# A change to a kernel

A Trainium2 kernel in raw Bass. Each change is traced through the code before it is run; then its result is given, and at the end why.

## The inputs

From the reference program:

~~~python
D_MODEL = 2048
BATCH = 1
SEQ = 256
DEPTH = 2
DEC_BATCH = 8
DEC_SEQ = 4
PAST_LEN = 1024
PAGE_SIZE = 128
D_MIX = 2 * D_MODEL
SSD_WIDTH = D_MIX // 2
SSD_HEAD_DIM = 64
SSD_HEADS = SSD_WIDTH // SSD_HEAD_DIM
SSD_GROUPS = 4
SSD_STATE = 128
SSD_CONV = 4
SSD_CHUNK = 128
SSD_CONV_CH = SSD_WIDTH + 2 * SSD_GROUPS * SSD_STATE
ATT_WIDTH = D_MIX // 4
HEAD_DIM = 64
N_Q_HEADS = ATT_WIDTH // HEAD_DIM
N_KV_HEADS = 4
Q_PER_KV = N_Q_HEADS // N_KV_HEADS
WINDOW = 128
ATT_BLOCK = 128
ROPE_THETA = 10000.0
W_BUF = min(WINDOW, PAST_LEN)
SC_WIDTH = D_MIX // 4
SC_CONV = 3
PLE_DIM = 256
EPS = 1e-6
IN_SIZES = (SSD_WIDTH, SSD_CONV_CH, SSD_HEADS,
            ATT_WIDTH, N_KV_HEADS * HEAD_DIM, N_KV_HEADS * HEAD_DIM, ATT_WIDTH,
            SC_WIDTH, SC_WIDTH, SC_WIDTH, SC_WIDTH)
N_IN = sum(IN_SIZES)
kernel_name = "hybrid_ssd_swa_shortconv_step"
_drawn_inputs = setup_inputs
def setup_inputs(seed: int = 0) -> dict:
    key = jax.random.key(seed)
    ks = jax.random.split(key, 24)
    f32 = jnp.float32
    nrm = lambda k, shape, scale: jax.random.normal(k, shape, f32) * scale
    dt0 = jnp.exp(jax.random.uniform(ks[16], (DEPTH, SSD_HEADS), f32, math.log(1e-3), math.log(1e-1)))
    return {
        "x_prompt": nrm(ks[0], (BATCH, SEQ, D_MODEL), 1.0),
        "x_sample": nrm(ks[1], (DEC_BATCH, DEC_SEQ, D_MODEL), 1.0),
        "p_prompt": nrm(ks[2], (DEPTH, BATCH, SEQ, PLE_DIM), 1.0),
        "p_sample": nrm(ks[3], (DEPTH, DEC_BATCH, DEC_SEQ, PLE_DIM), 1.0),
        "state_ssd_conv": nrm(ks[4], (DEPTH, DEC_BATCH, SSD_CONV - 1, SSD_CONV_CH), 1.0),
        "state_ssm": nrm(ks[5], (DEPTH, DEC_BATCH, SSD_HEADS, SSD_HEAD_DIM, SSD_STATE), 0.1),
        "cache_k": nrm(ks[6], (DEPTH, DEC_BATCH, W_BUF, N_KV_HEADS, HEAD_DIM), 1.0),
        "cache_v": nrm(ks[7], (DEPTH, DEC_BATCH, W_BUF, N_KV_HEADS, HEAD_DIM), 1.0),
        "state_sc_conv": nrm(ks[8], (DEPTH, DEC_BATCH, SC_CONV - 1, SC_WIDTH), 1.0),
        "w_in": nrm(ks[9], (DEPTH, D_MODEL, N_IN), D_MODEL ** -0.5),
        "w_out": nrm(ks[10], (DEPTH, D_MIX, D_MODEL), D_MIX ** -0.5),
        "norm_pre": 1.0 + nrm(ks[11], (DEPTH, D_MODEL), 0.02),
        "norm_post": 1.0 + nrm(ks[12], (DEPTH, D_MODEL), 0.02),
        "ssd_conv_w": nrm(ks[13], (DEPTH, SSD_CONV, SSD_CONV_CH), SSD_CONV ** -0.5),
        "ssd_conv_b": nrm(ks[14], (DEPTH, SSD_CONV_CH), 0.02),
        "ssd_a_log": jnp.log(jax.random.uniform(ks[15], (DEPTH, SSD_HEADS), f32, 1.0, 16.0)),
        "ssd_dt_bias": dt0 + jnp.log(-jnp.expm1(-dt0)),
        "ssd_d": 1.0 + nrm(ks[17], (DEPTH, SSD_HEADS), 0.02),
        "ssd_norm": 1.0 + nrm(ks[18], (DEPTH, SSD_WIDTH), 0.02),
        "attn_sinks": nrm(ks[19], (DEPTH, N_Q_HEADS), 0.5),
        "sc_conv_w": nrm(ks[20], (DEPTH, SC_CONV, SC_WIDTH), SC_CONV ** -0.5),
        "ple_proj": nrm(ks[21], (DEPTH, PLE_DIM, D_MODEL), PLE_DIM ** -0.5),
        "ple_gate": nrm(ks[22], (DEPTH, D_MODEL, D_MODEL), D_MODEL ** -0.5),
    }
def setup_inputs(seed=0):
    import zlib
    import numpy as np
    out = dict(_drawn_inputs(seed))
    spreads = {}
    factors = {'norm_post': 3.053, 'ssd_d': 4.681, 'ssd_norm': 2.895, 'attn_sinks': 25.593}
    for name, (base, spread) in spreads.items():
        noise = np.random.default_rng([zlib.crc32(name.encode()), seed]).standard_normal(out[name].shape)
        drawn = base * np.exp(spread * noise) if base else spread * noise
        out[name] = __import__('jax').numpy.asarray(drawn.astype(out[name].dtype))
    for name, factor in factors.items():
        out[name] = (out[name] * factor).astype(out[name].dtype)
    return out
~~~

## The kernel

This version passes the check below. Parts that the changes do not touch are left out, as marked.

~~~python
from contextlib import ExitStack
import concourse.bass as bass
from concourse import mybir
F32 = mybir.dt.float32
F32R = mybir.dt.float32r
ALU = mybir.AluOpType
ACT = mybir.ActivationFunctionType
AX = mybir.AxisListType
P = 128
DEPTH = 2
DM = 2048
KT = DM // P
# ... lines 13 to 15 left out
T = NPR + NSM
G = 4
HG = 8
HD = 64
NST = 128
GW = HG * HD
EPS = 1e-6
BLK = P
UNIT = KT * BLK
NEW_STATES = {19: ((0, "T1", 5), (1, "A0", 8)), 20: ((2, "A1", 7), (3, "T0", 6), (4, "T1", 6)),
              21: ((5, "A0", 9), (6, "A1", 8), (7, "T0", 7))}
PRE_U = 4
GRP_U = 22
OUT_U0 = PRE_U + G * GRP_U
# ... lines 30 to 36 left out
C_ID = 2 * T
C_TRI = C_ID + P
C_ONE = C_TRI + T
C_SEQ = C_ONE + P
C_EPS = C_SEQ + NB
NCONST = C_EPS + 2
NMASK = 3 * P + NB * P + NSM
G_CW, G_CB = 0, 24
# ... lines 45 to 52 left out
def hybrid_step(nc, wts, wdt, x0, p_t, npre, npost, gpar, dtpar, s0_t, kc_t, vc_t, cs_in, sc_in, consts, masks, resets,
                xs, kout, vout, kold, vold, conv_out, scv_out, ssm_p, ssm_s):
    ctx = ExitStack()
    with ctx:
        def sem(name):
            return ctx.enter_context(nc.semaphore(name))
        def sb(name, cols, dt=F32):
            return ctx.enter_context(nc.sbuf_tensor(name, [P, cols], dt))
# ... lines 61 to 63 left out
        HHI = sb("h_hi", KT * T, F32R)
        HLO = sb("h_lo", KT * T, F32R)
        YX = sb("y_or_x", 2 * KT * T)
        CST = sb("cst", NCONST)
        GP = sb("gpar_sb", NGP)
# ... lines 69 to 79 left out
        RS = sb("rs", T)
        RV = sb("rs_v", T)
        RA = sb("rs_a", T)
        SQ = sb("sq", T)
# ... lines 84 to 86 left out
        SQI = sb("sq_tile", T)
# ... lines 88 to 100 left out
        Z2 = cut(4 * T).rearrange("p (t n) -> p t n", n=T)
# ... lines 102 to 153 left out
        YHI = post.enter_context(nc.sbuf_tensor("yssd_hi", [P, KT * T], F32R))
        YLO = post.enter_context(nc.sbuf_tensor("yssd_lo", [P, KT * T], F32R))
# ... lines 156 to 158 left out
        DTRAW = YX[:, KT * T:KT * T + UNIT]
        PRAW = YX[:, KT * T:KT * T + 2 * T]
        COS, SIN = CST[:, C_COS:C_COS + T], CST[:, C_SIN:C_SIN + T]
        ID, ONES = CST[:, C_ID:C_ID + P], CST[:, C_ONE:C_ONE + P]
# ... lines 163 to 165 left out
        class Bank:
            def __init__(self, name, pre, grp, post_):
                self.t = ctx.enter_context(nc.psum_tensor(name, [P, 512], F32))
                self.full, self.free = sem(name + "_full"), sem(name + "_free")
                self.pre, self.grp, self.per = pre, grp, pre + G * grp + post_
            def in_pre(self, L, n):
                return L * self.per + (n + 1)
            def in_grp(self, L, g, n):
                return L * self.per + g * self.grp + (self.pre + n + 1)
            def in_post(self, L, n):
                return L * self.per + (self.pre + G * self.grp + n + 1)
        A0, A1 = Bank("a0", 0, 10, 0), Bank("a1", 0, 9, 0)
        YB, YO = Bank("yb", 0, 7, 0), Bank("yo", 0, 7, 0)
        T0, T1 = Bank("t0", 3, 8, 1), Bank("t1", 2, 8, 0)
        BANKS = {"A0": A0, "A1": A1, "T0": T0, "T1": T1}
        SIDE = [A0, A1, YB, YO, T0, T1]
        raw_landed = [sem(f"raw_landed{i}") for i in range(2)]
        hi_done, lo_done, lop_done = sem("hi_done"), sem("lo_done"), sem("lop_done")
        units_used, e_filled = sem("units_used"), sem("e_filled")
        bank_free = [sem(f"main_free{i}") for i in range(2)]
        const_in, layer_in, dtw_in, xres_in, p_in = (sem(n) for n in ("const_in", "layer_in", "dtw_in", "xres_in", "p_in"))
# ... lines 187 to 193 stand in the diff
        k_swapped, k_ready, v_ready, v_tok, k_stored, v_stored = (
            sem(n) for n in ("k_swapped", "k_ready", "v_ready", "v_tok", "k_stored", "v_stored"))
        old_copied = sem("old_copied")
        gp_in, att_in, msk_in, sin_in = sem("gp_in"), sem("att_in"), sem("msk_in"), sem("sin_in")
        st_in = [sem(f"st_in{i}") for i in range(4)]
        b3_ready, x3_hi, x3_ready = sem("b3_ready"), sem("x3_hi"), sem("x3_ready")
        q_swapped, q_ready, qsm_ready = sem("q_swapped"), sem("q_ready"), sem("qsm_ready")
        th_ready, th_used = sem("th_ready"), sem("th_used")
        att_max, att_exp, att_prob, smp_max, smp_exp, smp_prob = (
            sem(n) for n in ("att_max", "att_exp", "att_prob", "smp_max", "smp_exp", "smp_prob"))
        pt_ready, pts_ready, os_ready, att_done = (
            sem(n) for n in ("pt_ready", "pts_ready", "os_ready", "att_done"))
        tap_done, conv_sum, xc_ready, conv_saved, csout_stored = (
            sem(n) for n in ("tap_done", "conv_sum", "xc_ready", "conv_saved", "csout_stored"))
        tg_ready, bt_ready, bm_ready, xt_ready = (
            sem(n) for n in ("tg_ready", "bt_ready", "bm_ready", "xt_ready"))
        decay_ready, mh_ready, ea_ready, s0_ready, y_used, y_gated, y_sq = (
            sem(n) for n in ("decay_ready", "mh_ready", "ea_ready", "s0_ready", "y_used", "y_gated", "y_sq"))
        s1_ready, smp_state, s1_stored, state_stored, ssd_done = (
# ... lines 213 to 218 stand in the diff
        passed = {e: sem("passed_" + e) for e in ("pe", "dve", "pool")}
        def wait_alone(eng, name, s, v):
            eng.wait_ge(s, v)
            eng.sem_inc(passed[name], 1)
        def unit(L, k):
            return L * LAYER_U + k
# ... lines 225 to 230 left out
        def it(L, g, per=1, n=0):
            return L * (G * per) + g * per + (n + 1)
        def smp(ap, w=NS):
            return ap.rearrange("p (b t) -> p b t", t=w)
        def fsmp(ap, k):
# ... lines 236 to 256 stand in the diff
                sp.dma_start(DTP[0:32, 0:2], dtpar[L]).then_inc(layer_in, 16)
                sp.dma_start(RST[0:32, :], resets).then_inc(layer_in, 16)
                for k in (2, 3):
                    load_unit(unit(L, k), k % 2)
                with sp.Fori(0, G) as g:
                    for k in range(GRP_U):
                        load_unit(gunit(L, g, k), k % 2)
                        if k == 3:
                            sp.wait_ge(smp_state, it(L, g))
                            sp.wait_ge(y_sq, it(L, g))
                            sp.wait_ge(s1_stored, L * (G * 16) + g * 16 + 16)
# ... lines 268 to 277 left out
                        if k == 4:
                            sp.wait_ge(ssd_done, it(L, g))
# ... lines 280 to 283 left out
                        if 15 <= k < 19:
                            i = k - 15
                            if i == 0:
# ... lines 287 to 313 stand in the diff
            wait = pe.wait_ge
            def product(out, s, n, hi, lo, k, start, stop):
                w_hi, w_lo = WHI[s][:, n * BLK:(n + 1) * BLK], WLO[s][:, n * BLK:(n + 1) * BLK]
                x_hi_, x_lo_ = hi[:, k * T:(k + 1) * T], lo[:, k * T:(k + 1) * T]
                mm(out, w_hi, x_hi_, start=start, stop=False)
# ... lines 319 to 327 stand in the diff
                for k in range(KT):
                    last = product(MAIN[b][:, 0:T], b, k, HHI, HLO, k, k == 0, k == KT - 1)
                last.then_inc(units_used, 1)
            pe.sem_inc(units_used, 2)
            for b in bank_free:
                pe.sem_inc(b, 1)
            for bk in SIDE:
                pe.sem_inc(bk.free, 1)
            wait(const_in, 16)
            with pe.Fori(0, DEPTH) as L:
                wait(xsq_sum, L + 1)
                wait(T0.free, T0.in_pre(L, 0))
                mm(T0.t[:, 0:T], ONES, SQ[:, :], start=True, stop=True).then_inc(T0.full, 1)
                for k in range(PRE_U):
                    if k == 0:
                        wait_unit(unit(L, 0))
# ... lines 344 to 352 left out
                        for n in range(KT):
                            w, wl = YHI[:, n * BLK:(n + 1) * BLK], YLO[:, n * BLK:(n + 1) * BLK]
                            c0 = n * T
# ... lines 356 to 376 left out
                with pe.Fori(0, G) as g:
                    def use(bk, n):
                        wait(bk.free, bk.in_grp(L, g, n))
# ... lines 380 to 431 left out
                    for k in range(GRP_U):
# ... lines 433 to 496 left out
                        if k == 15:
                            wait(xt_ready, it(L, g, 3, 1))
                            wait(bt_ready, it(L, g))
                            use(T1, 4)
                            mm(T1.t[:, :], BT[:, 0, :], XW[:, 0, :], start=True, stop=True).then_inc(T1.full, 1)
# ... lines 502 to 508 left out
                                wait(xt_ready, it(L, g, 3, 2))
                                wait(s0_ready, it(L, g))
                            wait(st_in[k - 16], L * (G * 16) + g * 16 + 16)
                            y_pair(k - 16)
# ... lines 513 to 542 stand in the diff
                for m in range(2):
                    out_tile(unit(L, OUT_U0 + 2 * m), m, L * fb0 + (OUT_U0 // 2 + 1), True)
                with pe.Fori(1, KT // 2) as mp:
                    for m in range(2):
                        out_tile(L * LAYER_U + mp * 4 + (OUT_U0 + 2 * m), m, L * fb0 + mp + (OUT_U0 // 2 + 1), False)
                wait(p_hi, L + 1)
                wait(p_lo, L + 1)
                for s in range(2):
                    wait_unit(unit(L, PLE_U0 + s))
                    for m in range(8):
                        wait(bank_free[m % 2], L * fb0 + ((OUT_U0 + KT + 8 * s) // 2 + m // 2 + 1))
                        if s == 0 and m == 2:
                            wait(mix_added, L * KT + (KT + 2))
                            wait(T0.free, T0.in_post(L, 0))
                            mm(T0.t[:, 0:T], ONES, SQ[:, :], start=True, stop=True).then_inc(T0.full, 1)
                        product(MAIN[m % 2][:, 0:T], s, 2 * m, HHI, HLO, KT - 2, True, False)
                        product(MAIN[m % 2][:, 0:T], s, 2 * m + 1, HHI, HLO, KT - 1, False, True).then_inc(e_filled, 1)
                    pe.drain().then_inc(units_used, 1)
                for m in range(2):
                    wait_unit(unit(L, GATE_U0 + m))
# ... lines 563 to 569 left out
                with pe.Fori(1, KT // 2) as mp:
                    for m in range(2):
                        project(L * LAYER_U + mp * 2 + (GATE_U0 + m), m, L * fb0 + mp + ((OUT_U0 + 2 * KT) // 2 + 1))
        @block.scalar
        def _(act):
            fn = nc.scalar.activation
            def split_hi(u, s, h=None):
                act.wait_ge(units_used, u + 1)
                act.wait_ge(raw_landed[s], h)
                fn(WHI[s][:, :], RAW[s][:, :], ACT.Copy).then_inc(hi_done, 1)
# ... lines 580 to 584 left out
            def swap(dst, src):
                for a, b in ((0, 32), (32, 0), (64, 96), (96, 64)):
                    last = fn(dst[a:a + 32, :], src[b:b + 32, 0:T], ACT.Copy)
# ... lines 588 to 596 stand in the diff
            act.dma_start(xs[0], YX[:, 0:KT * T]).then_inc(x_slab0, 16)
            act.wait_ge(const_in, 16)
            act.sem_inc(state_stored, 16)
            act.sem_inc(s1_stored, 16)
            act.sem_inc(csout_stored, 16)
            act.sem_inc(scout_stored, 16)
# ... lines 603 to 613 stand in the diff
                for k in range(PRE_U):
                    act.wait_ge(units_used, used(unit(L, k)))
                    split_hi(unit(L, k + 2), k % 2, landed(L, k + 2))
                    if k < 2:
                        swap(KSW[:, k, :], MAIN[k % 2]).then_inc(k_swapped, 1)
                    else:
                        fn(VTT[:, k - 2, :], MAIN[k % 2][:, 0:T], ACT.Copy).then_inc(v_ready, 1)
                        act.drain().then_inc(bank_free[k % 2], 1)
                    if k == 0:
                        act.wait_ge(dt_abs, L + 1)
                        fn(DTE[0:32, :], DTU[0:32, :], ACT.Exp, scale=-1.0).then_inc(dt_exp, 1)
                        act.wait_ge(dt_u, L + 1)
                        fn(DTC[0:32, :], DTU[0:32, :], ACT.Ln).then_inc(dt_ln, 1)
                    if k == 1:
                        act.wait_ge(dt_ac, L + 1)
                        fn(W0[0:32, :], DTE[0:32, :], ACT.Exp, scale=-1.0).then_inc(dt_wexp, 1)
# ... lines 630 to 649 left out
                with act.Fori(0, G) as g:
# ... lines 651 to 669 left out
                    for k in range(GRP_U):
# ... lines 671 to 690 left out
                        if 8 <= k < 14:
# ... lines 692 to 702 left out
                            fn(s[:, :], f[:, 0:CW], ACT.Identity, scale=GP[:, G_CW + 4 * t:G_CW + 4 * t + 1],
                               bias=GP[:, G_CB + t:G_CB + t + 1]).then_inc(tap_done, 1)
# ... lines 705 to 755 left out
                        if k == 15:
                            act.wait_ge(T1.full, T1.in_grp(L, g, 4))
                            fn(S0, T1.t[:, :], ACT.Copy).then_inc(s0_ready, 1)
                            act.drain().then_inc(T1.free, 1)
# ... lines 760 to 762 left out
                        if k == 16:
                            act.wait_ge(xt_ready, it(L, g, 3, 2))
                            for q in (0, 2):
                                last = fn(X3[q * NSM:(q + 1) * NSM, :], XW[0:NSM, 2, :], ACT.Copy)
# ... lines 767 to 770 left out
                        if k == 20:
                            act.wait_ge(s1_ready, it(L, g))
                            act.dma_start(ssm_p[L, g], S1).then_inc(s1_stored, 16)
                    rsqrt(T1, T1.in_grp(L, g, 7), 1.0 / GW, C_EPS + 1)
                    act.wait_ge(smp_state, it(L, g) + 1)
                    act.dma_start(ssm_s[L, g], S0T).then_inc(state_stored, 16)
                    act.wait_ge(sc_saved, it(L, g, 2, 1) + 1)
# ... lines 778 to 790 stand in the diff
                        split_hi(L * LAYER_U + mp * 4 + (OUT_U0 + q + 2), q % 2,
                                 L * (LAYER_U // 2 * 16) + mp * 32 + ((OUT_U0 + q + 2) // 2 * 16 + 16))
                        if q % 2:
                            m = q // 2
                            act.wait_ge(units_used, L * LAYER_U + mp * 4 + used(OUT_U0 + 2 * m + 1))
                            act.wait_ge(mix_added, L * KT + mp * 2 + (m + 1))
                            fn(MIX[:, bass.ds((mp * 2 + m) * T, T)], MAIN[m][:, 0:T], ACT.Copy)
                            fn(MSQ[m][:, :], MAIN[m][:, 0:T], ACT.Square).then_inc(mix_sq, 1)
                            act.drain().then_inc(bank_free[m], 1)
                act.wait_ge(p_in, L * 16 + 16)
                fn(HHI[:, (KT - 2) * T:KT * T], PRAW, ACT.Copy).then_inc(p_hi, 1)
                lag = 10
                for m in range(KT + lag):
                    if m == 2:
                        rsqrt(T0, T0.in_post(L, 0), 1.0 / DM, C_EPS)
# ... lines 806 to 809 left out
                    if m < KT:
                        act.wait_ge(e_filled, L * KT + (m + 1))
                        c0 = (KT + m) * T
                        if m == 0:
                            act.wait_ge(p_lo, L + 1)
                        fn(YX[:, c0:c0 + T], MAIN[m % 2][:, 0:T], ACT.Copy, scale=0.5).then_inc(bank_free[m % 2], 1)
                    if m >= lag and m % 2 == 0:
                        c0 = (m - lag) * T
                        act.wait_ge(x_mid, L * (KT // 2) + ((m - lag) // 2 + 1))
                        fn(HHI[:, c0:c0 + 2 * T], YX[:, c0:c0 + 2 * T], ACT.Copy).then_inc(x_hi, 1)
                def square(m, n):
                    act.wait_ge(x_out, L * KT + n + (m + 1))
                    act.wait_ge(x_added, L * KT + n + (m + 1))
                    c0 = (KT - 2 + m) * T if isinstance(n, int) else bass.ds((n + m) * T, T)
                    src = YX[:, c0:c0 + T] if isinstance(n, int) else YX[:, c0]
                    fn(MSQ[m][:, :], src, ACT.Square).then_inc(x_sq, 1)
                with act.Fori(0, KT // 2 - 1) as mp:
                    for m in range(2):
                        act.wait_ge(units_used, L * LAYER_U + mp * 2 + used(GATE_U0 + m))
                        split_hi(L * LAYER_U + mp * 2 + (GATE_U0 + m + 2), m,
                                 L * (LAYER_U // 2 * 16) + mp * 16 + ((GATE_U0 + m + 2) // 2 * 16 + 16))
# ... lines 831 to 841 stand in the diff
            act.wait_ge(csout_stored, DEPTH * G * 16 + 16)
            act.wait_ge(scout_stored, DEPTH * G * 16 + 16)
            act.wait_ge(s1_stored, DEPTH * G * 16 + 16)
            act.wait_ge(state_stored, DEPTH * G * 16 + 16)
        @block.vector
        def _(dve):
            tt, ts, stt = nc.vector.tensor_tensor, nc.vector.tensor_scalar, nc.vector.scalar_tensor_tensor
            def lo(dst, raw, hi):
# ... lines 850 to 867 stand in the diff
                tt(swapped, swapped, SIN, ALU.mult)
                dve.drain()
# ... lines 870 to 875 stand in the diff
            dve.sem_inc(xc_ready, 2)
            dve.sem_inc(y_used, 1)
            dve.sem_inc(smp_state, 1)
            for f in FB:
                nc.vector.memset(f[:, 0:3], 0.0)
            for j in range(1, 4):
                dve.wait_ge(xsq_done, j + 1)
                tt(XSQ[:, 0:4 * T], XSQ[:, 0:4 * T], XSQ[:, 4 * j * T:4 * (j + 1) * T], ALU.add)
                dve.drain()
            tt(XSQ[:, 0:2 * T], XSQ[:, 0:2 * T], XSQ[:, 2 * T:4 * T], ALU.add)
            dve.drain()
            tt(SQ[:, :], XSQ[:, 0:T], XSQ[:, T:2 * T], ALU.add).then_inc(xsq_sum, 1)
            dve.wait_ge(const_in, 16)
            with dve.Fori(0, DEPTH) as L:
                split_lo(unit(L, 0), 0)
                rsqrt(T0, L * 6 + 1, 1.0 / DM, EPS)
                dve.wait_ge(layer_in, L * 64 + 64)
                for i in range(KT):
                    f = HF[i % 4]
                    if i >= 4:
                        dve.wait_ge(h_lo, L * KT + (i - 3))
                    stt(f, YX[:, i * T:(i + 1) * T], NRM[:, i:i + 1], RS[:, :], ALU.mult, ALU.mult).then_inc(h_scaled, 1)
                dve.wait_ge(dt_hi, L + 1)
                lo(YLO[:, 0:UNIT], DTRAW, YHI[:, 0:UNIT]).then_inc(dt_lo, 1)
                split_lo(unit(L, 1), 1)
                def step_sizes():
                    dve.wait_ge(T1.full, T1.in_pre(L, 0))
                    ts(DTR[0:32, :], T1.t[0:32, 0:T], DTP[0:32, 0:1], None, ALU.add).then_inc(T1.free, 1)
                    dve.drain()
                    stt(DTU[0:32, :], DTR[0:32, :], -1.0, DTR[0:32, :], ALU.mult, ALU.max).then_inc(dt_abs, 1)
                    dve.wait_ge(dt_exp, L + 1)
                    ts(DTU[0:32, :], DTE[0:32, :], 1.0, None, ALU.add).then_inc(dt_u, 1)
                    dve.drain()
                    ts(W0[0:32, :], DTU[0:32, :], -1.0, None, ALU.add)
# ... lines 910 to 936 left out
                with dve.Fori(0, G) as g:
# ... lines 938 to 978 left out
                    for k in range(GRP_U):
# ... lines 980 to 1107 left out
                        if k == 17:
                            dve.wait_ge(x3_hi, it(L, g))
                            lo(X3[NSM:2 * NSM, :], XW[0:NSM, 2, :], X3[0:NSM, :]).then_inc(x3_ready, 1)
                        if 16 <= k < 20:
                            gated_y(k - 16)
                        if k == 18:
                            dve.wait_ge(T0.full, T0.in_grp(L, g, 5))
                            dve.wait_ge(s1_stored, L * (G * 16) + g * 16 + 16)
# ... lines 1116 to 1118 left out
                            tt(S1, T0.t[:, :], S1, ALU.add).then_inc(T0.free, 1)
                            dve.drain().then_inc(s1_ready, 1)
                        if k >= 19:
                            for b_, name, n in NEW_STATES[k]:
                                bk = BANKS[name]
                                st = S0T[:, b_ * GW:(b_ + 1) * GW]
                                dve.wait_ge(bk.full, bk.in_grp(L, g, n))
                                stv = st.rearrange("p (h d) -> p h d", d=HD)
                                tt(stv, stv, DEC[:, :, 1 + b_:2 + b_].to_broadcast([P, HG, HD]), ALU.mult)
                                dve.drain()
                                tt(st, bk.t[:, :], st, ALU.add).then_inc(bk.free, 1)
                    dve.drain().then_inc(smp_state, 1)
                    rsqrt(T1, L * 6 + g + 2, 1.0 / GW, 4 * EPS)
# ... lines 1132 to 1149 stand in the diff
                    for i in (2 * j, 2 * j + 1):
                        mix = MIX[:, i * T:(i + 1) * T]
                        stt(mix, mix, NRM[:, KT + i:KT + i + 1], RS[:, :], ALU.mult, ALU.mult)
                    dve.drain()
                    x = YX[:, c0:c0 + 2 * T]
                    tt(x, x, MIX[:, c0:c0 + 2 * T], ALU.add).then_inc(x_mid, 1)
                split_lo(unit(L, GATE_U0 + 1), 1)
                def add_gated(mp, m):
                    dve.wait_ge(th_ready, L * 72 + mp * 2 + (56 + m + 1))
                    stt(RA[:, :], TH[m][:, 0:T], 1.0, YX[:, bass.ds((mp * 2 + KT + m) * T, T)], ALU.add, ALU.mult).then_inc(th_used, 1)
                    dve.drain().then_inc(bank_free[m], 1)
                    x = YX[:, bass.ds((mp * 2 + m) * T, T)]
                    tt(x, x, RA[:, :], ALU.add).then_inc(x_out, 1)
# ... lines 1163 to 1168 left out
                dve.drain().then_inc(x_most, 1)
                for m in range(2):
                    dve.wait_ge(th_ready, L * 72 + (70 + m + 1))
                    e0, x_0 = (2 * KT - 2 + m) * T, (KT - 2 + m) * T
                    stt(RA[:, :], TH[m][:, 0:T], 1.0, YX[:, e0:e0 + T], ALU.add, ALU.mult).then_inc(th_used, 1)
                    dve.drain().then_inc(bank_free[m], 1)
                    tt(YX[:, x_0:x_0 + T], YX[:, x_0:x_0 + T], RA[:, :], ALU.add).then_inc(x_out, 1)
                    last = dve.drain()
                last.then_inc(x_final, 1)
        @block.gpsimd
        def _(pool):
            tt = nc.gpsimd.tensor_tensor
            def lo(dst, raw, hi):
# ... lines 1182 to 1189 stand in the diff
            pool.sem_inc(mix_added, 2)
            pool.sem_inc(x_added, 2)
            pool.sem_inc(y_sq, 1)
            pool.wait_ge(const_in, 16)
            with pool.Fori(0, DEPTH) as L:
                split_lo(unit(L, 0), 0)
                for i in range(KT):
                    pool.wait_ge(h_hi, L * KT + (i + 1))
                    lo(HLO[:, i * T:(i + 1) * T], HF[i % 4], HHI[:, i * T:(i + 1) * T]).then_inc(h_lo, 1)
                split_lo(unit(L, 1), 1)
                for k in range(PRE_U):
# ... lines 1201 to 1206 stand in the diff
                            f = FB[t % 2]
                            if t == 0:
                                pool.wait_ge(csout_stored, L * (G * 16) + g * 16 + 16)
# ... lines 1210 to 1212 left out
                        if k == 13:
                            pool.wait_ge(b3_ready, it(L, g))
                            w = 3 * NSM
                            tt(BM3[0:w, :, :], B3[0:w, :].bitcast(F32).unsqueeze(1).to_broadcast([w, NB, P]),
                               CST[0:w, C_SEQ:C_SEQ + NB].unsqueeze(2).to_broadcast([w, NB, P]), ALU.mult).then_inc(bm_ready, 1)
                        if k in (6, 20):
                            i = k // 20
                            if i == 0:
                                pool.wait_ge(scout_stored, L * (G * 16) + g * 16 + 16)
# ... lines 1222 to 1240 stand in the diff
                with pool.Fori(0, KT // 2) as mp:
                    for q in range(4):
                        split_lo(L * LAYER_U + mp * 4 + (OUT_U0 + q + 2), q % 2)
                        if q % 2:
                            m = q // 2
                            pool.wait_ge(mix_sq, L * KT + mp * 2 + (m + 1))
                            tt(SQ[:, :], SQ[:, :], MSQ[m][:, :], ALU.add).then_inc(mix_added, 1)
                            pool.drain()
                split_lo(unit(L, GATE_U0), 0)
                for j in range(KT // 2):
                    pool.wait_ge(x_hi, L * (KT // 2) + (j + 1))
                    c0, c1 = 2 * j * T, 2 * (j + 1) * T
                    lo(HLO[:, c0:c1], YX[:, c0:c1], HHI[:, c0:c1]).then_inc(x_lo, 1)
                split_lo(unit(L, GATE_U0 + 1), 1)
                wait_alone(pool, "pool", T0.full, T0.in_post(L, 0))
# ... lines 1256 to 1274 left out
def shape_constants():
# ... lines 1276 to 1278 left out
    inv = np.exp(f(-np.log(10000.0)) * np.arange(half, dtype=f) * f(2.0 / HD))
# ... lines 1280 to 1396 left out
    sp = o["ssm_p"].reshape(D, G, NST, HG, HD).transpose(0, 1, 3, 4, 2).reshape(D, 1, 32, HD, NST)
# ... lines 1398 to 1401 left out
~~~

## The check

Each version is built for the chip and then run in the instruction-level simulator with its race detector on. The run must end, and the outputs must be finite and agree with the reference within bounds. A version can fail by a data race, a semaphore race, a deadlock, NaN or inf, wrong values, a read of memory that it has not written, or a refusal by the build. The simulator fills memory that was never written with NaN and refuses most reads of bytes that still belong to an earlier tile. The race detector takes semaphore waits and drains, with what follows from them, as order. Queue order serves between TensorE's matmuls and transposes, except in the row-tile case below; on another engine it does not order a compute instruction's write after an earlier compute instruction's read, whatever the distance. It also counts as data races, when nothing orders them, two engines on one PSUM bank and 32-partition quadrant, reads included; two matmuls from different row tiles of one tiling mode into one bank and quadrant; and two Pool instructions in which different Q7 cores both read or both write the same 16 partitions, the cores being counted from each operand's start partition. A wait on an engine's compute instruction covers its earlier compute instructions. Most reads of SBUF or PSUM bytes last written under another tensor's name are refused, padding included.

## Change 1, to the kernel above

~~~diff
--- before.py
+++ after.py
@@ -187,7 +187,7 @@
         x_first, x_most, x_final, x_stored, x_slab0 = (sem(n) for n in ("x_first", "x_most", "x_final", "x_stored", "x_slab0"))
         x_out, x_sq, x_added = sem("x_out"), sem("x_sq"), sem("x_added")
         xsq_done, xsq_sum, h_scaled, h_hi, h_lo = (sem(n) for n in ("xsq_done", "xsq_sum", "h_scaled", "h_hi", "h_lo"))
-        norm_ln = sem("norm_ln")
+        norm_read, norm_ln = sem("norm_read"), sem("norm_ln")
         dt_hi, dt_lo = sem("dt_hi"), sem("dt_lo")
         dt_abs, dt_exp, dt_u, dt_ln, dt_ac, dt_wexp, dt_ready, tok_ready = (
             sem(n) for n in ("dt_abs", "dt_exp", "dt_u", "dt_ln", "dt_ac", "dt_wexp", "dt_ready", "tok_ready"))
@@ -213,6 +213,7 @@
             sem(n) for n in ("s1_ready", "smp_state", "s1_stored", "state_stored", "ssd_done"))
         c_ready, u_ready, stap_done, sc_done, sc_saved, scout_stored = (
             sem(n) for n in ("c_ready", "u_ready", "stap_done", "sc_done", "sc_saved", "scout_stored"))
+        y_lop = sem("y_lop")
         y_hi, y_lo, mix_sq, mix_added, p_hi, p_lo = (
             sem(n) for n in ("y_hi", "y_lo", "mix_sq", "mix_added", "p_hi", "p_lo"))
         x_mid, x_hi, x_lo = sem("x_mid"), sem("x_hi"), sem("x_lo")
@@ -236,21 +237,24 @@
             return smp(ap[:, k + NPR:k + NPR + NB * (k + NS)], k + NS)
         def pool_blocks(k):
             return 12 if k is not None and k >= 14 else 8
+        def y_split(j):
+            return (4 <= j < 8 or (j >= 8 and j % 2 == 0)), (j % 4 if j < 8 else 4 + (j - 8) // 2)
+        def y_pair_at(j):
+            c = 2 * (j % 8) * T
+            return c, c + (KT * T if j < 8 else 0)
         block = ctx.enter_context(nc.Block())
         @block.sync
         def _(sp):
-            def load_unit(u, s, guard=True):
-                if guard:
-                    sp.wait_ge(hi_done, u - 1)
-                    sp.wait_ge(lo_done, u - 1)
-                    sp.wait_ge(lop_done, u - 1)
+            def load_unit(u, s):
+                for split in (hi_done, lo_done, lop_done):
+                    sp.wait_ge(split, u + 1)
                 sp.dma_start(RAW[s][:, :], wts[u]).then_inc(raw_landed[s], 16)
             sp.dma_start(YX[:, 0:KT * T], x0).then_inc(x_first, 16)
             sp.dma_start(CST[:, :], consts).then_inc(const_in, 16)
             with sp.Fori(0, DEPTH) as L:
+                for k in range(2):
+                    load_unit(unit(L, k), k)
                 sp.wait_ge(x_final, L + 1)
-                for k in range(2):
-                    load_unit(unit(L, k), k, False)
                 sp.dma_start(DTRAW, wdt[L]).then_inc(dtw_in, 16)
                 sp.dma_start(NRM[:, 0:KT], npre[L]).then_inc(layer_in, 16)
                 sp.dma_start(NRM[:, KT:2 * KT], npost[L]).then_inc(layer_in, 16)
@@ -287,27 +291,24 @@
                                 sp.wait_ge(att_done, it(L, g))
                             sp.dma_start(S0T.rearrange("p (b n) -> p b n", b=NB)[:, :, i * P:(i + 1) * P],
                                          s0_t[L, g].rearrange("p (b n) -> p b n", b=NB)[:, :, i * P:(i + 1) * P]).then_inc(st_in[i], 16)
-                with sp.Fori(0, KT // 2) as m:
+                for k in range(4):
+                    load_unit(unit(L, OUT_U0 + k), k % 2)
+                sp.wait_ge(y_hi, L * 16 + 16)
+                sp.wait_ge(y_lo, L * 8 + 8)
+                sp.wait_ge(y_lop, L * 8 + 8)
+                sp.wait_ge(x_slab0, 16)
+                sp.wait_ge(x_stored, L * 32 + 32)
+                sp.dma_start(PRAW, p_t[L]).then_inc(p_in, 16)
+                sp.dma_start(YX[:, 0:2 * T], xs[L][:, 0:2 * T]).then_inc(xres_in, 16)
+                with sp.Fori(1, KT // 2) as m:
                     for k in range(4):
                         load_unit(L * LAYER_U + m * 4 + (OUT_U0 + k), k % 2)
+                    sp.dma_start(YX[:, bass.ds(m * (2 * T), 2 * T)], xs[L][:, bass.ds(m * (2 * T), 2 * T)]).then_inc(xres_in, 16)
                 for k in range(2):
                     load_unit(unit(L, PLE_U0 + k), k)
-                sp.wait_ge(y_hi, L * 8 + 8)
-                sp.wait_ge(y_lo, L * 8 + 8)
-                sp.wait_ge(x_slab0, 16)
-                sp.wait_ge(x_stored, L * 32 + 32)
-                sp.dma_start(YX[:, 0:KT * T], xs[L]).then_inc(xres_in, 16)
-                sp.dma_start(PRAW, p_t[L]).then_inc(p_in, 16)
                 with sp.Fori(0, KT // 2) as m:
                     for k in range(2):
                         load_unit(L * LAYER_U + m * 2 + (GATE_U0 + k), k % 2)
-                c0 = (KT - 2) * T
-                sp.wait_ge(x_most, L + 1)
-                sp.dma_start(xs[L + 1][:, 0:c0], YX[:, 0:c0]).then_inc(x_stored, 16)
-                sp.wait_ge(x_final, L + 2)
-                sp.dma_start(xs[L + 1][:, c0:KT * T], YX[:, c0:KT * T]).then_inc(x_stored, 16)
-            sp.wait_ge(x_stored, DEPTH * 32 + 32)
-            sp.wait_ge(x_slab0, 16)
         @block.tensor
         def _(pe):
             mm, tr = nc.tensor.matmul, nc.tensor.transpose
@@ -319,9 +320,8 @@
                 mm(out, w_hi, x_lo_, start=False, stop=False)
                 return mm(out, w_lo, x_hi_, start=False, stop=stop)
             def wait_unit(u):
-                wait(hi_done, u + 1)
-                wait(lo_done, u + 1)
-                wait(lop_done, u + 1)
+                for split in (hi_done, lo_done, lop_done):
+                    wait(split, u + 3)
             def project(u, b, fb):
                 wait_unit(u)
                 wait(bank_free[b], fb)
@@ -513,30 +513,32 @@
                         if k == 17:
                             use(T0, 5)
                             mm(T0.t[:, :], BT[:, 1, :], XW[:, 1, :], start=True, stop=True).then_inc(T0.full, 1)
-                        if k == 21:
-                            wait(y_sq, it(L, g) + 1)
-                            use(T1, 7)
-                            mm(T1.t[:, 0:T], ONES, SQ[:, :], start=True, stop=True).then_inc(T1.full, 1)
                         if k >= 19:
                             if k == 19:
                                 wait(bm_ready, it(L, g))
                                 wait(x3_ready, it(L, g))
                             for b, bk, n in NEW_STATES[k]:
                                 new_state(b, BANKS[bk], n)
+                        if k == 21:
+                            wait(y_sq, it(L, g) + 1)
+                            use(T1, 7)
+                            mm(T1.t[:, 0:T], ONES, SQ[:, :], start=True, stop=True).then_inc(T1.full, 1)
+                def wait_pair(j):
+                    wait(y_hi, L * KT + (j + 1))
+                    by_dve, n = y_split(j)
+                    wait(y_lo if by_dve else y_lop, L * 8 + (n + 1))
                 def out_tile(u, b, fb, pieces):
                     wait_unit(u)
                     wait(bank_free[b], fb)
                     for k in range(KT):
-                        if pieces and k % 4 == 0:
-                            wait(y_hi, L * 8 + (k // 4 + 1))
-                            wait(y_lo, L * 8 + (k // 4 + 1))
+                        if pieces and k % 2 == 0:
+                            wait_pair(k // 2)
                         last = product(MAIN[b][:, 0:T], 0, k, HHI, HLO, k, k == 0, False)
                     last.then_inc(units_used, 1)
                     wait_unit(u + 1)
                     for k in range(KT):
-                        if pieces and k % 4 == 0:
-                            wait(y_hi, L * 8 + (4 + k // 4 + 1))
-                            wait(y_lo, L * 8 + (4 + k // 4 + 1))
+                        if pieces and k % 2 == 0:
+                            wait_pair((KT + k) // 2)
                         last = product(MAIN[b][:, 0:T], 1, k, YHI, YLO, k, False, k == KT - 1)
                     last.then_inc(units_used, 1)
                 fb0 = LAYER_F // 2
@@ -588,9 +590,10 @@
                 return last
             def rsqrt(bank, ready, inv, eps_col):
                 act.wait_ge(bank.full, ready)
-                fn(RV[:, :], bank.t[:, 0:T], ACT.Ln, scale=inv, bias=CST[:, eps_col:eps_col + 1])
+                fn(RV[:, :], bank.t[:, 0:T], ACT.Ln, scale=inv, bias=CST[:, eps_col:eps_col + 1]).then_inc(norm_read, 1)
                 act.drain()
                 fn(RS[:, :], RV[:, :], ACT.Exp, scale=-0.5).then_inc(norm_ln, 1)
+            act.sem_inc(hi_done, 2)
             act.wait_ge(x_first, 16)
             for j in range(4):
                 fn(XSQ[:, j * 4 * T:(j + 1) * 4 * T], YX[:, j * 4 * T:(j + 1) * 4 * T], ACT.Square).then_inc(xsq_done, 1)
@@ -603,11 +606,11 @@
             with act.Fori(0, DEPTH) as L:
                 split_hi(unit(L, 0), 0, landed(L, 0))
                 rsqrt(T0, T0.in_pre(L, 0), 1.0 / DM, C_EPS)
+                act.wait_ge(dtw_in, L * 16 + 16)
+                fn(YHI[:, 0:UNIT], DTRAW, ACT.Copy).then_inc(dt_hi, 1)
                 for i in range(KT):
                     act.wait_ge(h_scaled, L * KT + (i + 1))
                     fn(HHI[:, i * T:(i + 1) * T], HF[i % 4], ACT.Copy).then_inc(h_hi, 1)
-                act.wait_ge(dtw_in, L * 16 + 16)
-                fn(YHI[:, 0:UNIT], DTRAW, ACT.Copy).then_inc(dt_hi, 1)
                 split_hi(unit(L, 1), 1, landed(L, 1))
                 act.wait_ge(layer_in, L * 64 + 64)
                 fn(DTP[0:32, 2:3], DTP[0:32, 1:2], ACT.Exp)
@@ -778,13 +781,12 @@
                     act.dma_start(scv_out[L, g], SCO[:, :]).then_inc(scout_stored, 16)
                 act.wait_ge(units_used, unit(L, OUT_U0 + 2))
                 act.wait_ge(sc_done, L * (G * 2) + (G * 2 + 1))
-                for j in range(4):
-                    c0 = (KT + 4 * j) * T
-                    fn(HHI[:, 4 * j * T:4 * (j + 1) * T], YX[:, c0:c0 + 4 * T], ACT.Copy).then_inc(y_hi, 1)
-                act.wait_ge(ssd_done, L * G + (G + 1))
-                act.wait_ge(s1_stored, L * (G * 16) + (G * 16 + 16))
-                for j in range(4):
-                    fn(YHI[:, 4 * j * T:4 * (j + 1) * T], YX[:, 4 * j * T:4 * (j + 1) * T], ACT.Copy).then_inc(y_hi, 1)
+                for j in range(KT):
+                    if j == 8:
+                        act.wait_ge(ssd_done, L * G + (G + 1))
+                        act.wait_ge(s1_stored, L * (G * 16) + (G * 16 + 16))
+                    c, y = y_pair_at(j)
+                    fn((HHI if j < 8 else YHI)[:, c:c + 2 * T], YX[:, y:y + 2 * T], ACT.Copy).then_inc(y_hi, 1)
                 act.wait_ge(state_stored, L * (G * 16) + (G * 16 + 16))
                 with act.Fori(0, KT // 2) as mp:
                     for q in range(4):
@@ -831,11 +833,18 @@
                         act.wait_ge(th_used, L * 72 + mp * 2 + (56 + m + 1))
                         fn(TH[m][:, 0:T], MAIN[m][:, 0:T], ACT.Tanh, scale=0.5).then_inc(th_ready, 1)
                         square(m, mp * 2)
+                c0 = (KT - 2) * T
+                act.wait_ge(x_most, L + 1)
+                act.dma_start(xs[L + 1][:, 0:c0], YX[:, 0:c0]).then_inc(x_stored, 16)
                 for m in range(2):
                     act.wait_ge(units_used, L * LAYER_U + used(GATE_U0 + KT - 2 + m))
                     act.wait_ge(th_used, L * 72 + (70 + m + 1))
                     fn(TH[m][:, 0:T], MAIN[m][:, 0:T], ACT.Tanh, scale=0.5).then_inc(th_ready, 1)
                     square(m, KT - 2)
+                act.wait_ge(x_final, L + 2)
+                act.dma_start(xs[L + 1][:, c0:KT * T], YX[:, c0:KT * T]).then_inc(x_stored, 16)
+            act.wait_ge(x_slab0, 16)
+            act.wait_ge(x_stored, DEPTH * 32 + 32)
             act.wait_ge(old_copied, DEPTH * 32)
             act.wait_ge(k_stored, DEPTH * 32)
             act.wait_ge(v_stored, DEPTH * 128)
@@ -850,18 +859,17 @@
                 return tt(dst, raw, hi.bitcast(F32), ALU.subtract)
             def split_lo(u, s, k=None):
                 n = (KT - pool_blocks(k)) * BLK
-                dve.wait_ge(hi_done, u + 1)
+                dve.wait_ge(hi_done, u + 3)
                 lo(WLO[s][:, 0:n], RAW[s][:, 0:n], WHI[s][:, 0:n]).then_inc(lo_done, 1)
             def rsqrt(bank, n, inv, eps):
+                dve.wait_ge(norm_read, n)
+                ts(RA[:, :], bank.t[:, 0:T], -0.5 * inv, -0.5 * eps, ALU.mult, ALU.add)
                 dve.wait_ge(norm_ln, n)
-                ts(RV[:, :], bank.t[:, 0:T], inv, eps, ALU.mult, ALU.add).then_inc(bank.free, 1)
-                tt(RA[:, :], RS[:, :], RS[:, :], ALU.mult)
+                tt(RV[:, :], RS[:, :], RS[:, :], ALU.mult).then_inc(bank.free, 1)
                 dve.drain()
-                tt(RA[:, :], RA[:, :], RV[:, :], ALU.mult)
+                tt(RV[:, :], RV[:, :], RA[:, :], ALU.mult)
                 dve.drain()
-                ts(RA[:, :], RA[:, :], -0.5, 1.5, ALU.mult, ALU.add)
-                dve.drain()
-                tt(RS[:, :], RS[:, :], RA[:, :], ALU.mult)
+                stt(RS[:, :], RV[:, :], 1.5, RS[:, :], ALU.add, ALU.mult)
                 dve.drain()
             def rotate(dst, swapped, main, b):
                 tt(dst, main[:, 0:T], COS, ALU.mult).then_inc(bank_free[b], 1)
@@ -870,6 +878,7 @@
                 return tt(dst, dst, swapped, ALU.add)
             dve.wait_ge(x_first, 16)
             dve.sem_inc(x_final, 1)
+            dve.sem_inc(lo_done, 2)
             dve.sem_inc(th_used, 2)
             dve.sem_inc(ssd_done, 1)
             dve.sem_inc(sc_done, 1)
@@ -1132,18 +1141,19 @@
                     for i in range(4):
                         stt(YX[:, bass.ds((g * 4 + i) * T, T)], Z2[:, i, :], GP[:, G_NW + i:G_NW + i + 1], RS[:, :], ALU.mult, ALU.mult)
                     dve.drain().then_inc(ssd_done, 1)
-                for j in range(8):
-                    hi, lo_ = ((HHI, HLO) if j < 4 else (YHI, YLO))
-                    c0, y0 = 4 * (j % 4) * T, ((KT if j < 4 else 0) + 4 * (j % 4)) * T
-                    dve.wait_ge(y_hi, L * 8 + (j + 1))
-                    lo(lo_[:, c0:c0 + 4 * T], YX[:, y0:y0 + 4 * T], hi[:, c0:c0 + 4 * T]).then_inc(y_lo, 1)
+                for j in range(KT):
+                    if y_split(j)[0]:
+                        c, y = y_pair_at(j)
+                        hi, rest = (HHI, HLO) if j < 8 else (YHI, YLO)
+                        dve.wait_ge(y_hi, L * KT + (j + 1))
+                        lo(rest[:, c:c + 2 * T], YX[:, y:y + 2 * T], hi[:, c:c + 2 * T]).then_inc(y_lo, 1)
                 with dve.Fori(0, KT // 2) as mp:
                     for q in range(4):
                         split_lo(L * LAYER_U + mp * 4 + (OUT_U0 + q + 2), q % 2)
                 dve.wait_ge(p_hi, L + 1)
                 lo(HLO[:, (KT - 2) * T:KT * T], PRAW, HHI[:, (KT - 2) * T:KT * T]).then_inc(p_lo, 1)
                 rsqrt(T0, L * 6 + 6, 1.0 / DM, EPS)
-                dve.wait_ge(xres_in, L * 16 + 16)
+                dve.wait_ge(xres_in, L * (KT * 8) + KT * 8)
                 split_lo(unit(L, GATE_U0), 0)
                 for j in range(KT // 2):
                     c0 = 2 * j * T
@@ -1182,8 +1192,9 @@
                 return tt(dst, raw, hi.bitcast(F32), ALU.subtract)
             def split_lo(u, s, k=None):
                 n = (KT - pool_blocks(k)) * BLK
-                pool.wait_ge(hi_done, u + 1)
+                pool.wait_ge(hi_done, u + 3)
                 lo(WLO[s][:, n:UNIT], RAW[s][:, n:UNIT], WHI[s][:, n:UNIT]).then_inc(lop_done, 1)
+            pool.sem_inc(lop_done, 2)
             pool.sem_inc(conv_saved, 2)
             pool.sem_inc(sc_saved, 1)
             pool.sem_inc(x_stored, 32)
@@ -1201,6 +1212,19 @@
                     split_lo(unit(L, k + 2), k % 2)
                 with pool.Fori(0, G) as g:
                     for k in range(GRP_U):
+                        if 17 <= k < 21:
+                            i = k - 17
+                            pool.wait_ge(y_gated, it(L, g, 4, i))
+                            if i == 0:
+                                tt(SQ[:, :], Z2[:, 0, :], Z2[:, 0, :], ALU.mult)
+                            else:
+                                tt(SQI[:, :], Z2[:, i, :], Z2[:, i, :], ALU.mult)
+                                pool.drain()
+                                tt(SQ[:, :], SQ[:, :], SQI[:, :], ALU.add)
+                            if i < 3:
+                                pool.drain()
+                            else:
+                                pool.drain().then_inc(y_sq, 1)
                         split_lo(gunit(L, g, k + 2), k % 2, k)
                         if 8 <= k < 14:
                             t = k - 8
@@ -1222,19 +1246,12 @@
                             wait_alone(pool, "pool", u_ready, it(L, g, 2, i))
                             nc.gpsimd.tensor_copy(SCO[:, i * 18:i * 18 + 2], USC[:, NPR:NPR + 2])
                             nc.gpsimd.tensor_copy(smp(SCO[:, i * 18 + 2:(i + 1) * 18], 2), fsmp(USC, 2)[:, :, 4:6]).then_inc(sc_saved, 1)
-                        if 17 <= k < 21:
-                            i = k - 17
-                            pool.wait_ge(y_gated, it(L, g, 4, i))
-                            if i == 0:
-                                tt(SQ[:, :], Z2[:, 0, :], Z2[:, 0, :], ALU.mult)
-                            else:
-                                tt(SQI[:, :], Z2[:, i, :], Z2[:, i, :], ALU.mult)
-                                pool.drain()
-                                tt(SQ[:, :], SQ[:, :], SQI[:, :], ALU.add)
-                            if i < 3:
-                                pool.drain()
-                            else:
-                                pool.drain().then_inc(y_sq, 1)
+                for j in range(KT):
+                    if not y_split(j)[0]:
+                        c, y = y_pair_at(j)
+                        hi, rest = (HHI, HLO) if j < 8 else (YHI, YLO)
+                        pool.wait_ge(y_hi, L * KT + (j + 1))
+                        lo(rest[:, c:c + 2 * T], YX[:, y:y + 2 * T], hi[:, c:c + 2 * T]).then_inc(y_lop, 1)
                 wait_alone(pool, "pool", ssd_done, L * G + (G + 1))
                 nc.gpsimd.memset(SQ[:, :], 0.0)
                 pool.drain()
~~~

### Trace

**Step 1. Inventory, in diff order.**
- New semaphores `norm_read` and `y_lop`; new helpers `y_split`, `y_pair_at`.
- `load_unit` loses `guard` and waits `u + 1` on `hi_done`, `lo_done`, `lop_done`; units 0 and 1 of a layer load before the `x_final` wait.
- SP: OUT loads peeled by four, then waits, `PRAW`, and the residual in eight slices on `xres_in`; the `xs[L + 1]` stores leave SP.
- PE: `wait_unit` uses `u + 3`; the `T1` use 7 matmul follows `new_state` at k 21; `out_tile` uses `wait_pair`.
- ACT: `norm_read`; `hi_done` seeded by 2; `dt_hi` copy before the `h_hi` loop; 16 `y_hi` copies; stores of `YX`.
- DVE: `split_lo` at `u + 3`, new `rsqrt`, `lo_done` seed, half of the y splits, `xres_in` target.
- Pool: the same `split_lo` and seed, the `SQ` block before `split_lo`, the other y splits.

**Step 2. Do the shifted counts agree?** With a seed of 2, `hi_done` is 2 plus the number of splits. Loading u needs units up to u-2 split, which is u-1 splits, so u+1. Reading u needs u+1 splits, so u+3. Unit 0 waits for 1 and unit 1 for 2: the seeds meet both. At L=1, `unit(1,1)` needs every unit of layer 0 split. The last gate split is mp=6, m=1: `GATE_U0 + 12 + 1 + 2` = `GATE_U0 + 15`, the last unit, inside layer 0. DVE seeds after `x_first`, whose DMA SP issues first, so there is no cycle. Each semaphore has one incrementing engine, and its first split comes behind `raw_landed`. Any use of these counts in the omitted lines cannot be read.

**Step 3. Can the early `YHI` write collide?** `fn(YHI[:, 0:UNIT], DTRAW...)` now follows ACT's `rsqrt(T0)`. That waited for `T0.full`, and PE waited for `xsq_sum`, so DVE's `XSQ` reads are finished whatever lies under `YHI`. Could it block the h chain? ACT needs `dtw_in`; SP issues that after two loads and `x_final` at L+1, all from the previous layer or the seeds. DVE's h loop may stall on `h_lo`, but nothing that SP's `wdt` DMA needs lies behind it. `HF` was still read by Pool when the old copy wrote `YHI`, since that copy waited for no `h_lo`, so an overlap there would not have passed.

**Step 4. New `rsqrt`.** ACT increments `norm_read` after Ln; DVE waits for n, then reads the bank into `RA`. ACT no longer touches the bank, so the two do not meet in it. `RA` gets -0.5·v with v = inv·bank + eps. After `norm_ln`, Exp has read `RV`, so `RV = RS*RS` may overwrite it. Then `RV*RA` = -0.5·v·y², and `stt` gives (that + 1.5)·y, the same Newton step. Drains separate each dependent pair; the `RA` and `RV` results meet their first reader after a drain. `bank.free` sits on the second instruction, and a wait on it covers the earlier bank read. Counts L*6+1, L*6+g+2, L*6+6 match six calls a layer. Does ACT's next Ln overwrite `RV` too early? In the next group `T1.full` depends on `y_sq`, then `y_gated`, which DVE issues after its drained `rsqrt`. Before the post call, Pool waited for `ssd_done`. Before the next layer, ACT waits for `x_final`. The operands are legal: one PSUM input, immediates, SBUF outputs.

**Step 5. PE at k 21.** `T1` use 6 is in `NEW_STATES[20]`, use 7 still follows it. DVE frees use 6 at its k 20. The states at k 21 use A0, A1 and T0 and need no `y_sq`. Order per bank is unchanged.

**Step 6. Pool squares before `split_lo`: a cycle?** At k=17 Pool waits for `y_gated` 0 before splitting unit 19. The pair on PE is at k=16, and unit 16 was split at Pool k=14. At k=20 it waits for `y_gated` 3, from PE k=19; unit 19 was split at Pool k=17. SP's `st_in[3]` is behind load 18, which needs unit 16. Load 21, which DVE's k=19 split may want, needs unit 19 from Pool. Nothing printed needs unit 22. `SQ` is rewritten after `y_gated` of the new group, behind the previous `rsqrt` and thus behind PE's read.

**Step 7. y splits.** DVE takes j = 4,5,6,7,8,10,12,14 with n = 0..7. Pool takes 0,1,2,3,9,11,13,15 with n = 0..7. Eight each per layer, matching `L * 8 + (n + 1)` and the SP waits. j=0: HHI columns 0:2T from YX 16T:18T. j=7: columns 14T. j=8: YHI 0 from YX 0. j=15: 14T. `out_tile` waits for pair k//2, then (16+k)//2, so 8..15. Coverage is complete.

**Step 8. Is Pool's new write into `HLO` and `YLO` ordered?** `y_hi` follows ACT's wait `units_used >= unit(L, OUT_U0 + 2)`: with its seed of 2, all units before OUT are used, so PE's `HLO` reads are over. For j≥8 ACT also waited for `ssd_done`, a DVE drain. Pool's own last `USC` read increments `sc_saved`, for which ACT waits before `y_hi`. PE waits for `y_lop` before reading. Pool's later `SQ` memset keeps its `ssd_done` wait.

**Step 9. SP residual.** SP loads OUT 0..3: the fourth needs OUT+1, split in the group loop at k=21. Then it waits for y counts, none of which needs a later load. `YX` is overwritten only after all 16 hi and 16 rest splits have read it. One slice plus seven is 8 DMAs, 128, and `KT * 8` is 128; the sole printed wait is for the full sum. m=7 ends at 16T. `PRAW` is at 16T:18T, and ACT's e writes there wait for `p_lo`. `xs[0]` is behind `x_slab0`, `xs[1]` behind `x_stored` 64.

**Step 10. Moved stores.** ACT waits for `x_most` before columns up to 14T and `x_final` at L+2 before the rest. DVE's last writes start at 14T, outside the first DMA. DVE needs only `th_ready`, which ACT issued before waiting for `x_final`. The removed final waits reappear on ACT: 32 + 2·32 = 96 = `DEPTH * 32 + 32`. Whoever protects `YX` from the group writes of layer 1 is in lines left out; the increments of `x_stored` per layer are unchanged.

**Step 11. Weighing.** No printed line yields a failure. The riskiest new access is Pool's write of `YLO` over bytes with other readers; `pool.wait_ge(y_hi, L * KT + (j + 1))`, behind ACT's `ssd_done`, `s1_stored`, `sc_saved` and `units_used` waits, closes it. The remaining doubt is the omitted users of shifted counts. The forecast is a pass.

Verdict before the run: it passes the check (chance of passing: 84 in 100).

### Result

The version passed the check.

## Why change 1 passed

A near version failed with a data race:

~~~text
PsumBankConflict: PSUM bank conflict (core 0): DVE READ(t0) and the earlier Activation READ(t0) both use PSUM bank 6, partitions 0-31, and nothing orders them: the earlier instruction is Activation instruction #7 and engine DVE is only synchronized with Activation instructions through #6.
Prior Instruction I-3670 : ACT Activation wait:S[t0_full]>=R[Activation_tmp_3667] out=[dt.float32@rs_v_set:[[288, 128], [1, 288]]] in=[dt.float32@t0_set:[[512, 128], [1, 288]], dt.float32@cst_set+1128:[[1130, 128], [1, 1]], 0.00048828125, 0] func=ActivationFunctionType.Ln 
[cut]
~~~

From that version to this one:

~~~diff
--- before.py
+++ after.py
@@ -188,5 +188,5 @@
         x_out, x_sq, x_added = sem("x_out"), sem("x_sq"), sem("x_added")
         xsq_done, xsq_sum, h_scaled, h_hi, h_lo = (sem(n) for n in ("xsq_done", "xsq_sum", "h_scaled", "h_hi", "h_lo"))
-        norm_ln = sem("norm_ln")
+        norm_read, norm_ln = sem("norm_read"), sem("norm_ln")
         dt_hi, dt_lo = sem("dt_hi"), sem("dt_lo")
         dt_abs, dt_exp, dt_u, dt_ln, dt_ac, dt_wexp, dt_ready, tok_ready = (
@@ -591,5 +591,5 @@
             def rsqrt(bank, ready, inv, eps_col):
                 act.wait_ge(bank.full, ready)
-                fn(RV[:, :], bank.t[:, 0:T], ACT.Ln, scale=inv, bias=CST[:, eps_col:eps_col + 1])
+                fn(RV[:, :], bank.t[:, 0:T], ACT.Ln, scale=inv, bias=CST[:, eps_col:eps_col + 1]).then_inc(norm_read, 1)
                 act.drain()
                 fn(RS[:, :], RV[:, :], ACT.Exp, scale=-0.5).then_inc(norm_ln, 1)
@@ -862,6 +862,6 @@
                 dve.wait_ge(hi_done, u + 3)
                 lo(WLO[s][:, 0:n], RAW[s][:, 0:n], WHI[s][:, 0:n]).then_inc(lo_done, 1)
-            def rsqrt(bank, full, n, inv, eps):
-                dve.wait_ge(bank.full, full)
+            def rsqrt(bank, n, inv, eps):
+                dve.wait_ge(norm_read, n)
                 ts(RA[:, :], bank.t[:, 0:T], -0.5 * inv, -0.5 * eps, ALU.mult, ALU.add)
                 dve.wait_ge(norm_ln, n)
@@ -898,5 +898,5 @@
             with dve.Fori(0, DEPTH) as L:
                 split_lo(unit(L, 0), 0)
-                rsqrt(T0, T0.in_pre(L, 0), L * 6 + 1, 1.0 / DM, EPS)
+                rsqrt(T0, L * 6 + 1, 1.0 / DM, EPS)
                 dve.wait_ge(layer_in, L * 64 + 64)
                 for i in range(KT):
@@ -1138,5 +1138,5 @@
                                 tt(st, bk.t[:, :], st, ALU.add).then_inc(bk.free, 1)
                     dve.drain().then_inc(smp_state, 1)
-                    rsqrt(T1, T1.in_grp(L, g, 7), L * 6 + g + 2, 1.0 / GW, 4 * EPS)
+                    rsqrt(T1, L * 6 + g + 2, 1.0 / GW, 4 * EPS)
                     for i in range(4):
                         stt(YX[:, bass.ds((g * 4 + i) * T, T)], Z2[:, i, :], GP[:, G_NW + i:G_NW + i + 1], RS[:, :], ALU.mult, ALU.mult)
@@ -1153,5 +1153,5 @@
                 dve.wait_ge(p_hi, L + 1)
                 lo(HLO[:, (KT - 2) * T:KT * T], PRAW, HHI[:, (KT - 2) * T:KT * T]).then_inc(p_lo, 1)
-                rsqrt(T0, T0.in_post(L, 0), L * 6 + 6, 1.0 / DM, EPS)
+                rsqrt(T0, L * 6 + 6, 1.0 / DM, EPS)
                 dve.wait_ge(xres_in, L * (KT * 8) + KT * 8)
                 split_lo(unit(L, GATE_U0), 0)
~~~

The easiest place to break is the early PSUM read in DVE's `rsqrt`. The kernel before the change ran `dve.wait_ge(norm_ln, n)` first, so ACT's Ln, drain and Exp were all past when DVE touched the bank. The change moves `ts(RA[:, :], bank.t[:, 0:T], ...)` ahead of that wait. `dve.wait_ge(norm_read, n)` keeps it right: `norm_read` is incremented by the Ln itself, ACT's only read of the bank in this norm. The later `norm_ln` wait still guards `RS` and the reuse of `RV`.

The near version waited for `bank.full` instead. The matmul's increment releases ACT and DVE alike, so nothing ordered their two reads. The message names exactly this: a DVE read of t0 against Activation #7 (the Ln, scale 0.00048828125, which is 1/2048), with DVE synchronized only through #6.

The deciding rule, that two engines on one bank and quadrant conflict even when both read, is stated by the check. The Trainium skill's page "PSUM — Partial Sum Buffer" agrees for the chip: ScalarE-read against VectorE-read raised `PSUM_COLLISION`, and colliding readers mostly got wrong data. The near version was not run on a chip.

The trace in hindsight. The forecast was right. Step 4 decided it: it tied `norm_read` to the Ln, saw that ACT leaves the bank afterwards, and counted six calls a layer (1 + 4 + 1), matching `L * 6 + 1`, `L * 6 + g + 2` and `L * 6 + 6`. Step 11 named Pool's `YLO` write as the riskiest access, while the near run failed at the bank read of step 4. Step 3 leaned partly on the old version having passed to rule out a hidden overlap of `HF` and `YHI`. Steps 2 and 10 left users of the shifted counts and the guard of `YX` in layer 1 to omitted lines; the pass settles both for the simulator.

To carry over. When a PSUM read on one engine is moved ahead of a wait on another engine's result, check that the new wait covers the other engine's read of that bank, because the matmul's own semaphore releases both readers together.
